# A change to a kernel

A Trainium2 kernel in Tile. Each change is traced through the code before it is run; then its result is given, and at the end why.

## The inputs

From the reference program:

~~~python
D_MODEL = 1024
BATCH = 1
SEQ = 256
DEPTH = 2
DEC_BATCH = 1
DEC_SEQ = 512
PAST_LEN = 128
HEAD_DIM = 64
GRID_W = 64
NA_HEADS = 8
NA_WIN_ROWS = 8
NA_WIN_COLS = 16
NA_QCOLS = 16
NA_KCOLS = 32
GQA_Q_HEADS = 8
GQA_KV_HEADS = 2
AXIAL_THETA = 10000.0
DIFF_HEADS = 8
D_FF = 4 * D_MODEL
ROPE_THETA = 10000.0
Q_BLOCK = 128
NORM_EPS = 1e-6
QK_NORM_EPS = 1e-6
SUBLN_EPS = 1e-5
A_WIDTH = NA_HEADS * HEAD_DIM
B_Q_WIDTH = GQA_Q_HEADS * HEAD_DIM
B_KV_WIDTH = GQA_KV_HEADS * HEAD_DIM
EVEN_IN = 3 * A_WIDTH + B_Q_WIDTH + 2 * B_KV_WIDTH
EVEN_OUT = A_WIDTH + B_Q_WIDTH
EVEN_SPLITS = [A_WIDTH, 2 * A_WIDTH, 3 * A_WIDTH, 3 * A_WIDTH + B_Q_WIDTH,
               3 * A_WIDTH + B_Q_WIDTH + B_KV_WIDTH]
DIFF_WIDTH = 2 * DIFF_HEADS * HEAD_DIM
ODD_IN = 3 * DIFF_WIDTH
ODD_SPLITS = [DIFF_WIDTH, 2 * DIFF_WIDTH]
N_EVEN = (DEPTH + 1) // 2
N_ODD = DEPTH // 2
kernel_name = "hybrid_natten_gqa_diffattn_encoder"
_drawn_inputs = setup_inputs
def setup_inputs(seed: int = 0) -> dict:
    key = jax.random.key(seed)
    ks = jax.random.split(key, 24)
    f32 = jnp.float32
    def normal(k, shape, scale):
        return jax.random.normal(k, shape, dtype=f32) * scale
    def gain(k, shape):
        return 1.0 + 0.02 * jax.random.normal(k, shape, dtype=f32)
    return {
        "x_prompt": normal(ks[0], (BATCH, SEQ, D_MODEL), 1.0),
        "x_sample": normal(ks[1], (DEC_BATCH, DEC_SEQ, D_MODEL), 1.0),
        "ln_mix_e": gain(ks[2], (N_EVEN, D_MODEL)),
        "w_in_e": normal(ks[3], (N_EVEN, D_MODEL, EVEN_IN), D_MODEL ** -0.5),
        "rpb": normal(ks[4], (N_EVEN, NA_HEADS, 2 * NA_WIN_ROWS - 1, 2 * NA_WIN_COLS - 1), 0.02),
        "q_norm_b": gain(ks[5], (N_EVEN, HEAD_DIM)),
        "k_norm_b": gain(ks[6], (N_EVEN, HEAD_DIM)),
        "w_out_e": normal(ks[7], (N_EVEN, EVEN_OUT, D_MODEL), EVEN_OUT ** -0.5),
        "ln_mix_o": gain(ks[8], (N_ODD, D_MODEL)),
        "w_in_o": normal(ks[9], (N_ODD, D_MODEL, ODD_IN), D_MODEL ** -0.5),
        "lambda_q1": normal(ks[10], (N_ODD, HEAD_DIM), 0.1),
        "lambda_k1": normal(ks[11], (N_ODD, HEAD_DIM), 0.1),
        "lambda_q2": normal(ks[12], (N_ODD, HEAD_DIM), 0.1),
        "lambda_k2": normal(ks[13], (N_ODD, HEAD_DIM), 0.1),
        "subln_g": gain(ks[14], (N_ODD, 2 * HEAD_DIM)),
        "w_out_o": normal(ks[15], (N_ODD, DIFF_WIDTH, D_MODEL), DIFF_WIDTH ** -0.5),
        "ln_mlp": gain(ks[16], (DEPTH, D_MODEL)),
        "w_up": normal(ks[17], (DEPTH, D_MODEL, D_FF), D_MODEL ** -0.5),
        "w_down": normal(ks[18], (DEPTH, D_FF, D_MODEL), D_FF ** -0.5),
        "ln_f": gain(ks[19], (D_MODEL,)),
    }
def setup_inputs(seed=0):
    import zlib
    import numpy as np
    out = dict(_drawn_inputs(seed))
    spreads = {}
    factors = {'ln_mix_e': 8.0,
     'rpb': 8.0,
     'q_norm_b': 8.0,
     'k_norm_b': 8.0,
     'ln_mix_o': 5.414,
     'lambda_q1': 200.0,
     'subln_g': 134.715,
     'ln_f': 22.993,
     'lambda_q2': 64.0,
     'lambda_k2': 30.24,
     'ln_mlp': 3.363}
    for name, (base, spread) in spreads.items():
        noise = np.random.default_rng([zlib.crc32(name.encode()), seed]).standard_normal(out[name].shape)
        drawn = base * np.exp(spread * noise) if base else spread * noise
        out[name] = jnp.asarray(drawn.astype(out[name].dtype))
    for name, factor in factors.items():
        out[name] = (out[name] * factor).astype(out[name].dtype)
    return out
~~~

## The kernel

This version passes the check below.

~~~python
import math
from contextlib import ExitStack
import numpy as np
import concourse.bass as bass
import concourse.tile as tile
from concourse import mybir
from concourse.masks import make_identity
from concourse._compat import with_exitstack
F32 = mybir.dt.float32
F32R = mybir.dt.float32r
AF = mybir.ActivationFunctionType
ALU = mybir.AluOpType
AX = mybir.AxisListType
P = 128
D = 1024
KD = D // P
TS = 512
TP = 256
NT = TS + TP
TT = NT // P
HD = 64
FF = 4 * D
NG = 4
GF = FF // P // NG
MASKED = -3.0e38
LAM_INIT = 0.8 - 0.6 * math.exp(-0.3)
SEGS = ((0, TS), (TS, NT))
@with_exitstack
def kernel_body(ctx: ExitStack, tc: tile.TileContext, a: dict, y: bass.AP):
    nc = tc.nc
    cpool = ctx.enter_context(tc.tile_pool(name="cpool", bufs=1))
    wpool = ctx.enter_context(tc.tile_pool(name="wpool", bufs=1))
    xpool = ctx.enter_context(tc.tile_pool(name="xpool", bufs=1))
    spool = ctx.enter_context(tc.tile_pool(name="spool", bufs=8))
    psum = ctx.enter_context(tc.tile_pool(name="psum", bufs=4, space=bass.MemoryType.PSUM))
    dram = ctx.enter_context(tc.tile_pool(name="dram", bufs=1, space=bass.MemoryType.DRAM))
    ident = cpool.tile([P, P], F32, name="ident")
    make_identity(nc, ident)
    ones = cpool.tile([P, 2], F32, name="ones")
    nc.vector.memset(ones, 1.0)
    nhalf = cpool.tile([P, 8], F32, name="nhalf")
    nc.vector.memset(nhalf, -0.5)
    gains = cpool.tile([P, 5, KD], F32, name="gains")
    nc.scalar.dma_start(gains, a["gains"])
    G_E, G_O, G_M0, G_M1, G_F = range(5)
    def ps_tile(tag, name):
        return psum.tile([P, 512], F32, tag=tag, name=name)
    woff = {}
    def wload(src, width, pieces=1):
        off = woff.get(src, 0)
        woff[src] = off + P * width
        raw = wpool.tile([P, 1024], F32, tag="wraw", name="wraw", bufs=3)[:, :width]
        view = a[src][off : off + P * width].rearrange("(p w) -> p w", w=width)
        w = width // pieces
        return raw, [lambda s=slice(i * w, (i + 1) * w): nc.sync.dma_start(raw[:, s], view[:, s]) for i in range(pieces)]
    def wsplit(hi, lo, raw, g, dve=False):
        if g is None:
            nc.scalar.activation(hi, raw, AF.Copy)
            nc.vector.tensor_tensor(out=lo, in0=raw, in1=hi.bitcast(F32), op=ALU.subtract)
            return
        if dve:
            nc.vector.tensor_scalar(hi, raw, g, None, op0=ALU.mult)
        else:
            nc.scalar.activation(hi, raw, AF.Copy, scale=g)
        nc.vector.scalar_tensor_tensor(out=lo, in0=raw, scalar=g, in1=hi.bitcast(F32), op0=ALU.mult, op1=ALU.subtract)
    def whilo(width):
        return (wpool.tile([P, 1024], F32R, tag="whi", name="whi", bufs=4)[:, :width],
                wpool.tile([P, 1024], F32R, tag="wlo", name="wlo", bufs=4)[:, :width])
    def wtile(src, blocks, width):
        raw, loads = wload(src, width)
        loads[0]()
        hi, lo = whilo(width)
        w = width // len(blocks)
        for i, g in enumerate(blocks):
            s = slice(i * w, (i + 1) * w)
            wsplit(hi[:, s], lo[:, s], raw[:, s], g)
        return hi, lo
    def wcol(tiles):
        def col(k, part, c0, w):
            b = (k % 4) * 256 + c0
            return tiles[k // 4][part][:, b : b + w]
        return col
    def gcol(g, k):
        return gains[:, g, k : k + 1]
    def wgroup(src, g):
        return wcol([wtile(src, [gcol(g, 4 * i + j) for j in range(4)], 1024) for i in range(2)])
    def split(src, name):
        hi = xpool.tile([P, NT], F32R, tag="xh", name=f"{name}h", bufs=8)
        lo = xpool.tile([P, NT], F32R, tag="xl", name=f"{name}l", bufs=8)
        nc.scalar.activation(hi, src, AF.Copy)
        nc.vector.tensor_tensor(out=lo, in0=src, in1=hi.bitcast(F32), op=ALU.subtract)
        return hi, lo
    class Norm:
        def __init__(self, temp):
            self.temp = temp
            self.acc = None
            self.n = 0
        def add(self, x, last=5):
            if self.acc is None:
                self.acc = cpool.tile([P, NT], F32, tag="acc", name="acc", bufs=1)
                nc.scalar.activation(self.acc, x, AF.Square)
            else:
                sq = self.temp()
                nc.scalar.activation(sq, x, AF.Square)
                eng = nc.vector if self.n >= last else nc.gpsimd
                eng.tensor_tensor(out=self.acc, in0=self.acc, in1=sq, op=ALU.add)
            self.n += 1
        def rstd(self):
            ss = ps_tile("at", "ss")
            for t in range(TT):
                nc.tensor.matmul(ss[:, 2 * t : 2 * t + 2], self.acc[:, t * P : (t + 1) * P], ones, start=True, stop=True)
            ms = spool.tile([P, TT], F32, tag="ms", name="ms", bufs=2)
            nc.vector.tensor_scalar(ms, ss[:, 0 : 2 * TT : 2], 1.0 / D, 1e-6, op0=ALU.mult, op1=ALU.add)
            rt = cpool.tile([P, TT], F32, tag="rt", name="rt", bufs=2)
            nc.gpsimd.tensor_tensor(out=rt, in0=ms, in1=nhalf[:, :TT], op=ALU.pow)
            return rt
    def spread(rt):
        R = cpool.tile([P, NT], F32, tag="R", name="R", bufs=1)
        for lo_, hi_ in SEGS:
            pb = ps_tile("at", "pb")
            for t in range(lo_ // P, hi_ // P):
                o = t * P - lo_
                nc.tensor.matmul(pb[:, o : o + P], rt[:, t : t + 1].broadcast_to([P, P]), ident, start=True, stop=True)
            nc.vector.tensor_copy(R[:, lo_:hi_], pb[:, : hi_ - lo_])
        return R
    def proj_tok(col, xs, t, ps):
        tk = slice(t * P, (t + 1) * P)
        for k in range(KD):
            xh, xl = xs[k]
            for i, (st, part) in enumerate(((xh, 0), (xh, 1), (xl, 0))):
                nc.tensor.matmul(ps[:, :256], st[:, tk], col(k, part, 0, 256),
                                 start=(k == 0 and i == 0), stop=(k == KD - 1 and i == 2))
            if k % 2 == 1:
                yield
    def proj_feat(lhs, xs, nk, pa, pb):
        for k in range(nk):
            xh, xl = xs[k]
            for i, (part, mv) in enumerate(((0, xh), (0, xl), (1, xh))):
                w = lhs(k, part)
                for ps, (s, e) in ((pa, SEGS[0]), (pb, SEGS[1])):
                    nc.tensor.matmul(ps[:, : e - s], w, mv[:, s:e],
                                     start=(k == 0 and i == 0), stop=(k == nk - 1 and i == 2))
            yield
    def run(gen):
        for _ in gen:
            pass
    class Chain:
        def __init__(self, gens):
            self.it = (None for g in gens for _ in g())
            self.n = 0
            self.due = []
        def later(self, steps, fn):
            self.due.append((self.n + steps, fn))
        def pull(self, to):
            while self.n < to:
                if next(self.it, self) is self:
                    break
                self.n += 1
                while self.due and self.due[0][0] <= self.n:
                    self.due.pop(0)[1]()
        def drain(self):
            self.pull(1 << 30)
            for _, fn in self.due:
                fn()
            self.due = []
    def attention(units, chain, targets):
        prev = None
        n = len(targets) - 1
        for i in range(n):
            a, b = targets[i], targets[i + 1]
            chain.pull(a)
            u = units[i]()
            u[0]()
            chain.pull(a + (b - a) // 2)
            if prev:
                prev[2]()
            chain.pull(b)
            u[1]()
            if prev:
                prev[3]()
            prev = u
        prev[2]()
        prev[3]()
    def evac_halves(pa, pb, fn):
        fn(pa[:, :TS], slice(0, TS))
        fn(pb[:, :TP], slice(TS, NT))
    def scores(out, q, k):
        nc.tensor.matmul(out, q[0], k[0], start=True, stop=False)
        nc.tensor.matmul(out, q[0], k[1], start=False, stop=False)
        nc.tensor.matmul(out, q[1], k[0], start=False, stop=True)
    flip = [0]
    def transposed(pool, blocks, tag, name):
        n = len(blocks)
        pt = ps_tile("at", f"{name}_ps")
        for i, b in enumerate(blocks):
            nc.tensor.transpose(out=pt[:, i * P : (i + 1) * P], in_=b, identity=ident)
        sb = pool.tile([P, 512], F32, tag=tag, name=name)
        flip[0] ^= 1
        if flip[0]:
            nc.vector.tensor_copy(sb[:, : n * P], pt[:, : n * P])
        else:
            nc.scalar.activation(sb[:, : n * P], pt[:, : n * P], AF.Copy)
        return sb
    def o_out(o_tok, pt, o_tile, t):
        nc.tensor.transpose(out=pt, in_=o_tok, identity=ident)
        nc.scalar.activation(o_tile[:, t * P : (t + 1) * P], pt, AF.Copy)
    def pair_norm(pool, pv, l2):
        ri = spool.tile([P, 2], F32, tag="ri", name="ri")
        nc.vector.reciprocal(ri, l2)
        o_tok = pool.tile([P, P], F32, tag="o_tok", name="o_tok", bufs=2)
        nc.vector.tensor_tensor(
            out=o_tok.rearrange("p (a b) -> p a b", b=HD),
            in0=pv[:, :256].rearrange("p (a b) -> p a b", b=HD)[:, 0:4:3, :],
            in1=ri[:, :, None].broadcast_to([P, 2, HD]), op=ALU.mult)
        return o_tok
    def ramp(marks):
        r = [int(round(m0 + (m1 - m0) * i / TT)) for m0, m1 in zip(marks, marks[1:]) for i in range(TT)]
        return r + [marks[-1]]
    def xo_tile(name):
        return xpool.tile([P, NT], F32, tag="xo", name=name, bufs=9)
    def even_attention():
        es = ExitStack()
        ap = es.enter_context(tc.tile_pool(name="eattn", bufs=2))
        xs, loads = [], []
        nm = Norm(lambda: ap.tile([P, NT], F32, tag="v", name="sq", bufs=3))
        raws, x0s = [], []
        for i in range(2):
            raw, ld = wload("w_in_e", 1024, 2)
            raws.append(raw)
            for j in range(2):
                loads.append(ld[j])
                for k in (4 * i + 2 * j, 4 * i + 2 * j + 1):
                    x0 = xo_tile("x0")
                    x0s.append(x0)
                    loads.append(lambda x0=x0, k=k: nc.sync.dma_start(x0, a["xT"][:, k, :]))
        for ld in loads:
            ld()
        w0 = [whilo(1024) for _ in range(2)]
        for k in range(KD):
            c = slice((k % 4) * 256, (k % 4) * 256 + 256)
            wsplit(w0[k // 4][0][:, c], w0[k // 4][1][:, c], raws[k // 4][:, c], gcol(G_E, k), True)
            xs.append(split(x0s[k], "x"))
            nm.add(x0s[k], 6)
        col0 = wcol(w0)
        rt = nm.rstd()
        ropeE = xo_tile("ropeE").rearrange("p (a t d) -> p a t d", a=2, d=HD)
        nc.scalar.dma_start(ropeE, a["ropeE"])
        qkg = ap.tile([P, 4, HD], F32, tag="qkg", name="qkg", bufs=1)
        nc.scalar.dma_start(qkg, a["qkg"])
        tabs = []
        for i, sc in ((0, HD ** -0.5), (1, 1.0)):
            tb = ropeE if i else xo_tile("tabq").rearrange("p (a t d) -> p a t d", a=2, d=HD)
            for j in range(2):
                nc.vector.scalar_tensor_tensor(
                    out=tb[:, j], in0=ropeE[:, j], scalar=sc,
                    in1=qkg[:, 2 * i + j, None, :].broadcast_to([P, TT, HD]), op0=ALU.mult, op1=ALU.mult)
            tabs.append(tb)
        def norm_rope(ps, nh, t, tab):
            w = nh * HD
            r = rt[:, t : t + 1]
            work = xo_tile("work")
            t0, t1, t2 = (work[:, i * 256 : i * 256 + w] for i in range(3))
            nc.scalar.activation(t0, ps, AF.Square, scale=r)
            ss = spool.tile([P, 4], F32, tag="ss", name="ss")[:, :nh]
            nc.vector.tensor_reduce(out=ss, in_=t0.rearrange("p (h d) -> p h d", d=HD), axis=AX.X, op=ALU.add)
            nc.vector.tensor_scalar(ss, ss, 1.0 / HD, 1e-6, op0=ALU.mult, op1=ALU.add)
            rn = spool.tile([P, 4], F32, tag="rn", name="rn")[:, :nh]
            nc.gpsimd.tensor_tensor(out=rn, in0=ss, in1=nhalf[:, :nh], op=ALU.pow)
            nc.vector.tensor_tensor(out=t1.rearrange("p (h d) -> p h d", d=HD), in0=ps.rearrange("p (h d) -> p h d", d=HD),
                                    in1=tab[:, 0, t, None, :].broadcast_to([P, nh, HD]), op=ALU.mult)
            xv = ps.rearrange("p (h a b d) -> p h a b d", a=2, b=2, d=16)
            tv = t2.rearrange("p (h a b d) -> p h a b d", a=2, b=2, d=16)
            bv = tab[:, 1, t, :].rearrange("p (a b d) -> p a b d", a=2, b=2, d=16)
            for b in range(2):
                nc.vector.tensor_tensor(
                    out=tv[:, :, :, b, :], in0=xv[:, :, :, 1 - b, :],
                    in1=bv[:, None, :, b, :].broadcast_to([P, nh, 2, 16]), op=ALU.mult)
            nc.vector.tensor_tensor(out=t1, in0=t1, in1=t2, op=ALU.add)
            nc.vector.tensor_scalar(rn, rn, r, None, op0=ALU.mult)
            for h in range(nh):
                c = slice(h * HD, (h + 1) * HD)
                nc.scalar.activation(t0[:, c], t1[:, c], AF.Copy, scale=rn[:, h : h + 1])
            return t0
        def put_T(o, dst, t):
            pt = ps_tile("at", "qkT")
            for i, d in enumerate(dst):
                c = slice(i * P, (i + 1) * P)
                tk = slice(t * P, (t + 1) * P)
                nc.tensor.transpose(out=pt[:, c], in_=o[:, c], identity=ident)
                nc.scalar.activation(d[:, 0, tk], pt[:, c], AF.Copy)
                nc.vector.tensor_tensor(out=d[:, 1, tk], in0=pt[:, c], in1=d[:, 0, tk].bitcast(F32), op=ALU.subtract)
        def qk(name):
            return ap.tile([P, 2, NT], F32R, tag="qk", name=name, bufs=7)
        kT, gv, gq, nv, nqk = [], [], {}, {}, {}
        def proj_kv():
            col = col0
            kT.append(qk("gk"))
            gv.append(ap.tile([P, 9, P], F32, tag="v", name="gv", bufs=3))
            for t in range(TT):
                ps = ps_tile("mm" if t < 4 else "at", "kvp")
                yield from proj_tok(col, xs, t, ps)
                nc.scalar.activation(gv[0][:, t, :], ps[:, P:256], AF.Copy, scale=rt[:, t : t + 1])
                o = norm_rope(ps[:, :P], 2, t, tabs[1])
                chain.later(9, lambda o=o, t=t: put_T(o, kT[:1], t))
        def proj_q(s):
            col = wgroup("w_in_e", G_E)
            for j in range(2):
                gq[2 * s + j] = qk(f"gq{2 * s + j}")
            for t in range(TT):
                ps = ps_tile("mm", "qp")
                yield from proj_tok(col, xs, t, ps)
                o = norm_rope(ps[:, :256], 4, t, tabs[0])
                chain.later(9, lambda o=o, t=t: put_T(o, [gq[2 * s], gq[2 * s + 1]], t))
        def gqa_unit(j, t):
            if t == 0:
                o[j] = xo_tile("go")
            q, k, v, o_tile = gq[j], kT[0], gv[0], o[j]
            tk = slice(t * P, (t + 1) * P)
            k0, nk = (0, 4) if t < 4 else (TS, 2)
            ks = slice(k0, k0 + nk * P)
            l2 = spool.tile([P, 2], F32, tag="l2", name="l2")
            es_, pts, st = [], [], {}
            def f_s():
                for h in range(2):
                    hp = slice(h * HD, (h + 1) * HD)
                    s = ps_tile("at", "gs")[:, : nk * P]
                    scores(s, (q[hp, 0, tk], q[hp, 1, tk]), (k[hp, 0, ks], k[hp, 1, ks]))
                    m = spool.tile([P, 1], F32, tag="m", name="m")
                    nc.vector.tensor_reduce(out=m, in_=s, axis=AX.X, op=ALU.max, negate=True)
                    e = ap.tile([P, 512], F32, tag="e", name="ge", bufs=3)
                    nc.scalar.activation(e[:, : nk * P], s, AF.Exp, bias=m, scale=1.0, accum_out=l2[:, h : h + 1])
                    es_.append(e)
            def f_t():
                for h in range(2):
                    pts.append(transposed(ap, [es_[h][:, i * P : (i + 1) * P] for i in range(nk)], "pt", "gpt"))
            def f_v():
                pv = ps_tile("at", "gpv")
                for h in range(2):
                    for i in range(nk):
                        nc.tensor.matmul(pv[:, h * P : (h + 1) * P], pts[h][:, i * P : (i + 1) * P],
                                         v[:, k0 // P + i, :], start=(i == 0), stop=(i == nk - 1))
                st["o"], st["pv"] = pair_norm(ap, pv, l2), pv
            def f_o():
                o_out(st["o"], st["pv"][:, 256:384], o_tile, t)
            return f_s, f_t, f_v, f_o
        def proj_v(n):
            col = wgroup("w_in_e", G_E)
            vs = [ap.tile([P, 9, P], F32, tag="v", name=f"nv{2 * n + j}", bufs=3) for j in range(2)]
            nv[2 * n], nv[2 * n + 1] = vs
            for t in range(TT):
                ps = ps_tile("mm", "vp")
                yield from proj_tok(col, xs, t, ps)
                for j in range(2):
                    nc.scalar.activation(vs[j][:, t, :], ps[:, j * P : (j + 1) * P], AF.Copy, scale=rt[:, t : t + 1])
            for v in vs:
                nc.sync.dma_start(v[0:64, 6:9, :], v[64:128, 0:3, :])
                nc.sync.dma_start(v[64:128, 6:9, :], v[0:64, 1:4, :])
        Rs = []
        def proj_pair(p):
            if not Rs:
                Rs.append(spread(rt))
            R = Rs[0]
            col = wgroup("w_in_e", G_E)
            nqk[p] = []
            for j, sc in ((0, HD ** -0.5), (1, 1.0)):
                d = qk(f"n{p}_{j}")
                nqk[p].append(d)
                pa, pb = ps_tile("mm", "npa"), ps_tile("mm", "npb")
                yield from proj_feat(lambda k, part: col(k, part, j * P, P), xs, KD, pa, pb)
                tmp = xo_tile("ntmp")
                def ev(ps, s):
                    nc.vector.scalar_tensor_tensor(out=tmp[:, s], in0=ps, scalar=sc, in1=R[:, s], op0=ALU.mult, op1=ALU.mult)
                evac_halves(pa, pb, ev)
                nc.scalar.activation(d[:, 0], tmp, AF.Copy)
                nc.vector.tensor_tensor(out=d[:, 1], in0=tmp, in1=d[:, 0].bitcast(F32), op=ALU.subtract)
        BAND = (0, 64, 192, 256)
        VT = ((0, 1), (6, 7), (7, 8), (2, 3), (4, 5), (4, 5))
        BI = (0, 1, 1, 2, 3, 4)
        nbias = {}
        def na_unit(p, t):
            if t == 0:
                o[4 + p] = xo_tile("no")
            q, k = nqk[p]
            v, o_tile = nv[p], o[4 + p]
            if BI[t] not in nbias or nbias[BI[t]][0] != p:
                b = ap.tile([P, 2, 256], F32, tag="nbias", name="nbias", bufs=3)
                nc.sync.dma_start(b, a["bias"][p, BI[t]])
                nbias[BI[t]] = (p, b)
            bias = nbias[BI[t]][1]
            tk = slice(t * P, (t + 1) * P)
            k0 = BAND[t] if t < 4 else TS
            ks = slice(k0, k0 + 256)
            l2 = spool.tile([P, 2], F32, tag="l2", name="l2")
            st = {}
            def f_s():
                s = ps_tile("at", "ns")
                e = st["e"] = ap.tile([P, 512], F32, tag="e", name="ne", bufs=3)
                for h in range(2):
                    hp = slice(h * HD, (h + 1) * HD)
                    c = slice(h * 256, (h + 1) * 256)
                    scores(s[:, c], (q[hp, 0, tk], q[hp, 1, tk]), (k[hp, 0, ks], k[hp, 1, ks]))
                    m = spool.tile([P, 1], F32, tag="m", name="m")
                    nc.vector.tensor_tensor_reduce(out=e[:, c], in0=s[:, c], in1=bias[:, h], scale=-1.0,
                                                   scalar=3.4e38, op0=ALU.add, op1=ALU.min, accum_out=m)
                    nc.scalar.activation(e[:, c], e[:, c], AF.Exp, bias=m, scale=-1.0, accum_out=l2[:, h : h + 1])
            def f_t():
                st["pt"] = transposed(ap, [st["e"][:, i * P : (i + 1) * P] for i in range(4)], "pt", "npt")
            def f_v():
                pv, pt = ps_tile("at", "npv"), st["pt"]
                for h in range(2):
                    for i in range(2):
                        nc.tensor.matmul(pv[:, h * P : (h + 1) * P], pt[:, (2 * h + i) * P : (2 * h + i + 1) * P],
                                         v[:, VT[t][i], :], start=(i == 0), stop=(i == 1))
                st["o"], st["pv"] = pair_norm(ap, pv, l2), pv
            def f_o():
                o_out(st["o"], st["pv"][:, 256:384], o_tile, t)
            return f_s, f_t, f_v, f_o
        o = [None] * 8
        x = [None] * KD
        G = lambda f, *args: lambda: f(*args)
        chain = Chain([proj_kv, G(proj_q, 0), G(proj_q, 1), G(proj_v, 0), G(proj_pair, 0), G(proj_pair, 1),
                       G(proj_v, 1), G(proj_pair, 2), G(proj_pair, 3),
                       lambda: out_proj("w_out_e", o, None, lambda m: a["xT"][:, m, :], x, 0)])
        units = [G(gqa_unit, j, t) for j in range(4) for t in range(TT)]
        units += [G(na_unit, p, t) for p in range(4) for t in range(TT)]
        attention(units, chain, ramp((52, 74, 92, 110, 126, 142, 174, 196, 232)))
        chain.drain()
        return o, x, es
    def odd_attention(xs, nm, sg, spill):
        es = ExitStack()
        ap = es.enter_context(tc.tile_pool(name="oattn", bufs=2))
        rope = ap.tile([P, 2, TT, 2, HD // 2], F32, tag="ropeO", name="ropeO", bufs=1)
        nc.scalar.dma_start(rope, a["ropeO"])
        lam = ap.tile([P, 4, HD], F32, tag="lam", name="lam", bufs=1)
        nc.scalar.dma_start(lam, a["lam"])
        lprod = ap.tile([P, 2, HD], F32, tag="lprod", name="lprod", bufs=1)
        nc.vector.tensor_tensor(out=lprod, in0=lam[:, 0:4:2, :], in1=lam[:, 1:4:2, :], op=ALU.mult)
        lsum = ap.tile([P, 2], F32, tag="lsum", name="lsum", bufs=1)
        nc.vector.tensor_reduce(out=lsum, in_=lprod, axis=AX.X, op=ALU.add)
        lexp = ap.tile([P, 2], F32, tag="lexp", name="lexp", bufs=1)
        nc.scalar.activation(lexp, lsum, AF.Exp)
        neglam = ap.tile([P, 1], F32, tag="neglam", name="neglam", bufs=1)
        nc.vector.tensor_scalar(neglam, lexp[:, 1:2], lexp[:, 0:1], LAM_INIT, op0=ALU.subtract, op1=ALU.subtract)
        rt = nm.rstd()
        vs, qks = {}, {}
        def proj_v(n):
            col = wgroup("w_in_o", G_O)
            v = vs[n] = ap.tile([P, TT, 256], F32, tag="v", name=f"dv{n}", bufs=2)
            for t in range(TT):
                ps = ps_tile("mm", "dvp")
                yield from proj_tok(col, xs, t, ps)
                nc.scalar.activation(v[:, t, :], ps[:, :256], AF.Copy, scale=rt[:, t : t + 1])
        def put_T(o, d, t):
            pt = ps_tile("at", "dqkT")
            tk = slice(t * P, (t + 1) * P)
            for i in range(2):
                nc.tensor.transpose(out=pt[:, i * P : (i + 1) * P], in_=o[:, i * P : (i + 1) * P], identity=ident)
            v = pt[:, :256].rearrange("p (a b) -> p a b", b=P)
            nc.scalar.activation(d[0][:, :, tk], v, AF.Copy)
            nc.vector.tensor_tensor(out=d[1][:, :, tk], in0=v, in1=d[0][:, :, tk].bitcast(F32), op=ALU.subtract)
        def proj_qk(h):
            col = wgroup("w_in_o", G_O)
            d = qks[h] = [ap.tile([P, 2, NT], F32R, tag="qk", name=f"d{h}_{i}", bufs=6) for i in range(2)]
            for t in range(TT):
                ps = ps_tile("mm", "dqk")
                yield from proj_tok(col, xs, t, ps)
                r = rt[:, t : t + 1]
                t1 = ap.tile([P, 256], F32, tag="t1", name="t1", bufs=2)
                t2 = ap.tile([P, 256], F32, tag="t2", name="t2", bufs=2)
                for g in range(2):
                    c = slice(g * P, (g + 1) * P)
                    for tt, j in ((t1, 0), (t2, 1)):
                        nc.vector.scalar_tensor_tensor(
                            out=tt[:, c].rearrange("p (a d) -> p a d", d=32),
                            in0=ps[:, c].rearrange("p (a d) -> p a d", d=32), scalar=r,
                            in1=rope[:, j, t, g, None, :].broadcast_to([P, 4, 32]), op0=ALU.mult, op1=ALU.mult)
                o = ap.tile([P, 256], F32, tag="rope_o", name="rope_o", bufs=3)
                ov = o.rearrange("p (g c b d) -> p b g c d", g=2, c=2, b=2)
                v1 = t1.rearrange("p (g b c d) -> p b g c d", g=2, b=2, c=2)
                v2 = t2.rearrange("p (g b c d) -> p b g c d", g=2, b=2, c=2)
                nc.gpsimd.tensor_tensor(out=ov[:, 0], in0=v1[:, 0], in1=v2[:, 1], op=ALU.subtract)
                nc.gpsimd.tensor_tensor(out=ov[:, 1], in0=v1[:, 1], in1=v2[:, 0], op=ALU.add)
                chain.later(4, lambda o=o, t=t: put_T(o, d, t))
        def diff_unit(h, t):
            if t == 0:
                o[h] = xo_tile("do")
            hi, lo = qks[h]
            v, o_tile = vs[h // 2], o[h]
            vc = slice((h % 2) * P, (h % 2) * P + P)
            tk = slice(t * P, (t + 1) * P)
            k0, nk = (0, 4) if t < 4 else (TS, 2)
            ks = slice(k0, k0 + nk * P)
            l2 = spool.tile([P, 2], F32, tag="l2", name="l2")
            ri = spool.tile([P, 2], F32, tag="ri", name="ri")
            st = {}
            def f_s():
                es_ = []
                for c in range(2):
                    hp = slice(c * HD, (c + 1) * HD)
                    s = ps_tile("at", "ds")[:, : nk * P]
                    scores(s, (hi[hp, 0, tk], lo[hp, 0, tk]), (hi[hp, 1, ks], lo[hp, 1, ks]))
                    m = spool.tile([P, 1], F32, tag="m", name="m")
                    nc.vector.tensor_reduce(out=m, in_=s, axis=AX.X, op=ALU.max, negate=True)
                    e = ap.tile([P, 512], F32, tag="e", name="de", bufs=4)[:, : nk * P]
                    nc.scalar.activation(e, s, AF.Exp, bias=m, scale=1.0, accum_out=l2[:, c : c + 1])
                    es_.append(e)
                nc.vector.reciprocal(ri, l2)
                cf = spool.tile([P, 1], F32, tag="cf", name="cf")
                nc.vector.scalar_tensor_tensor(out=cf, in0=ri[:, 1:2], scalar=l2[:, 0:1], in1=neglam, op0=ALU.mult, op1=ALU.mult)
                nc.vector.scalar_tensor_tensor(out=es_[0], in0=es_[1], scalar=cf, in1=es_[0], op0=ALU.mult, op1=ALU.add)
                st["e"] = es_[0]
            def f_t():
                st["pt"] = transposed(ap, [st["e"][:, i * P : (i + 1) * P] for i in range(nk)], "pt", "dpt")
            def f_v():
                pt = st["pt"]
                st["pv"] = ps_tile("at", "dpv")
                pv = st["pv"][:, :P]
                for i in range(nk):
                    nc.tensor.matmul(pv, pt[:, i * P : (i + 1) * P], v[:, k0 // P + i, vc], start=(i == 0), stop=(i == nk - 1))
                od = ap.tile([P, P], F32, tag="od", name="od", bufs=2)
                nc.scalar.activation(od, pv, AF.Copy, scale=ri[:, 0:1])
                sq = ap.tile([P, P], F32, tag="odq", name="odq", bufs=1)
                ss = spool.tile([P, 1], F32, tag="ss", name="ss")
                nc.scalar.activation(sq, od, AF.Square, accum_out=ss)
                nc.vector.tensor_scalar(ss, ss, 1.0 / P, 1e-5, op0=ALU.mult, op1=ALU.add)
                rn = spool.tile([P, 1], F32, tag="rn", name="rn")
                nc.gpsimd.tensor_tensor(out=rn, in0=ss, in1=nhalf[:, :1], op=ALU.pow)
                st["o"] = ap.tile([P, P], F32, tag="o_tok", name="o_tok", bufs=2)
                nc.vector.tensor_scalar(st["o"], od, rn[:, 0:1], None, op0=ALU.mult)
            def f_o():
                o_out(st["o"], st["pv"][:, P:256], o_tile, t)
            return f_s, f_t, f_v, f_o
        o = [None] * 8
        x = [None] * KD
        G = lambda f, *args: lambda: f(*args)
        order = []
        for h in range(8):
            order += [G(proj_v, h // 2)] * (h % 2 == 0) + [G(proj_qk, h)]
        chain = Chain(order + [lambda: out_proj("w_out_o", o, sg[:, 0:1], lambda m: spill[:, m, :], x, 0)])
        units = [G(diff_unit, h, t) for h in range(8) for t in range(TT)]
        attention(units, chain, ramp((54, 90, 126, 162, 198, 234, 270, 306, 336)))
        chain.drain()
        return o, x, es
    def out_proj(src, o, gain, xsrc, x, part):
        ks = range(0, 6) if part == 0 else range(6, 8)
        nk = len(ks)
        os_ = [split(o[k], "o") for k in ks]
        for m in range(KD):
            if part == 0:
                hi, lo = wtile(src, [gain], nk * P)
                base = 0
            else:
                if m % 4 == 0:
                    hi, lo = wtile(src, [gain], 4 * nk * P)
                base = (m % 4) * nk * P
            pa, pb = ps_tile("mm", "opa"), ps_tile("mm" if part == 0 else "at", "opb")
            yield from proj_feat(lambda k, prt: (hi, lo)[prt][:, base + k * P : base + (k + 1) * P], os_, nk, pa, pb)
            if part == 0:
                x[m] = xo_tile("x1")
                nc.sync.dma_start(x[m], xsrc(m))
            xm = x[m]
            evac_halves(pa, pb, lambda ps, s: nc.vector.tensor_tensor(out=xm[:, s], in0=ps, in1=xm[:, s], op=ALU.add))
    def split_norm(x, pool):
        nm = Norm(lambda: pool.tile([P, NT], F32, tag="sq", name="sq", bufs=1))
        xs = []
        for m in range(KD):
            xs.append(split(x[m], "x"))
            nm.add(x[m])
        return xs, nm
    def mlp(layer, x, xs, nm, mp):
        g = G_M0 + layer
        R = spread(nm.rstd())
        nxt, nn = [], Norm(lambda: mp.tile([P, NT], F32, tag="sq", name="sq", bufs=1))
        for grp in range(NG):
            hs = []
            for fp in range(GF // 2):
                col = wgroup("w_up", g)
                for f in range(2):
                    pa, pb = ps_tile("mm", "upa"), ps_tile("at", "upb")
                    run(proj_feat(lambda k, part: col(k, part, f * P, P), xs, KD, pa, pb))
                    av = mp.tile([P, NT], F32, tag="av", name="av", bufs=2)
                    evac_halves(pa, pb, lambda ps, s: nc.vector.scalar_tensor_tensor(
                        out=av[:, s], in0=ps, scalar=0.0, in1=R[:, s], op0=ALU.max, op1=ALU.mult))
                    nc.scalar.activation(av, av, AF.Square)
                    hh = mp.tile([P, NT], F32R, tag="hh", name="hh", bufs=10)
                    hl = mp.tile([P, NT], F32R, tag="hl", name="hl", bufs=10)
                    nc.scalar.activation(hh, av, AF.Copy)
                    nc.vector.tensor_tensor(out=hl, in0=av, in1=hh.bitcast(F32), op=ALU.subtract)
                    hs.append((hh, hl))
            for mq in range(KD // 2):
                ws = [wtile("w_down", [None], 1024) for _ in range(2)]
                for mi in range(2):
                    m = 2 * mq + mi
                    pa, pb = ps_tile("mm", "dna"), ps_tile("at", "dnb")
                    run(proj_feat(lambda k, part: ws[k // 4][part][:, (k % 4) * 256 + mi * P : (k % 4) * 256 + mi * P + P],
                              hs, GF, pa, pb))
                    xm = x[m]
                    evac_halves(pa, pb, lambda ps, s: nc.vector.tensor_tensor(out=xm[:, s], in0=ps, in1=xm[:, s], op=ALU.add))
                    if grp == NG - 1:
                        if layer == 0:
                            nxt.append(split(xm, "x"))
                        nn.add(xm)
        return nxt, nn
    o, x, es = even_attention()
    run(out_proj("w_out_e", o, None, None, x, 1))
    es.close()
    ms = ExitStack()
    mp = ms.enter_context(tc.tile_pool(name="mlp0", bufs=2))
    xs, nm = split_norm(x, mp)
    xs, nm = mlp(0, x, xs, nm, mp)
    spill = dram.tile([P, KD, NT], F32, name="spill")
    for m in range(KD):
        nc.sync.dma_start(spill[:, m, :], x[m])
    ms.close()
    sg = cpool.tile([P, 1], F32, name="sg")
    nc.scalar.dma_start(sg, a["subln"])
    nc.vector.tensor_scalar(sg, sg, 1.0 - LAM_INIT, None, op0=ALU.mult)
    o, x, es = odd_attention(xs, nm, sg, spill)
    run(out_proj("w_out_o", o, sg[:, 0:1], None, x, 1))
    es.close()
    mp = ctx.enter_context(tc.tile_pool(name="mlp1", bufs=2))
    xs, nm = split_norm(x, mp)
    _, nm = mlp(1, x, xs, nm, mp)
    R = spread(nm.rstd())
    for k in range(KD):
        yt = mp.tile([P, NT], F32, tag="av", name="yt", bufs=2)
        nc.vector.scalar_tensor_tensor(out=yt, in0=x[k], scalar=gains[:, G_F, k : k + 1], in1=R, op0=ALU.mult, op1=ALU.mult)
        nc.sync.dma_start(y[:, k, :], yt)
def _rope(pos, dim):
    inv = np.float32(1.0) / np.power(10000.0, np.arange(0, dim, 2, dtype=np.float32) / np.float32(dim), dtype=np.float64).astype(np.float32)
    ang = (pos.astype(np.float32)[:, None] * inv[None, :]).astype(np.float64)
    return np.cos(ang).astype(np.float32), np.sin(ang).astype(np.float32)
def _orders():
    ps = np.arange(TS).reshape(8, 64).T.reshape(-1)
    pp = np.arange(TP).reshape(4, 64).T.reshape(-1)
    return ps, pp
def _tok(tab):
    return np.ascontiguousarray(np.moveaxis(tab.reshape(TT, P, *tab.shape[1:]), 0, 1))
def _bias(rpb):
    out = np.full((8, P, 5, 256), MASKED, dtype=rpb.dtype)
    def fill(i, qrow, qcol, krow, kcol):
        win0 = np.clip(qcol - 8, 0, 48)[:, None]
        ok = (kcol[None] >= win0) & (kcol[None] < win0 + 16)
        dr = np.where(ok, krow[None] - qrow[:, None] + 7, 0)
        dc = np.where(ok, kcol[None] - qcol[:, None] + 15, 0)
        out[:, :, i, :] = np.where(ok[None], rpb[:, dr, dc], out[:, :, i, :])
    q, k = np.arange(P), np.arange(256)
    for i, (blk, band) in enumerate(((0, 0), (1, 8), (3, 32))):
        fill(i, q % 8, 16 * blk + q // 8, k % 8, band + k // 8)
    for i in range(2):
        fill(3 + i, q % 4, 32 * i + q // 4, k % 4, k // 4)
    return out.reshape(4, 2, P, 5, 256).transpose(0, 3, 2, 1, 4)
def _blk(w, cols):
    w = w[:, cols].reshape(2, 4, P, -1)
    return np.ascontiguousarray(w.transpose(0, 2, 1, 3)).reshape(-1)
def _layout(i):
    r = np.arange
    pos_s, pos_p = _orders()
    x = np.concatenate([i["x_sample"][0][pos_s], i["x_prompt"][0][pos_p]], 0)
    d = {"xT": np.ascontiguousarray(x.T.reshape(KD, P, NT).transpose(1, 0, 2))}
    g = np.stack([i["ln_mix_e"][0], i["ln_mix_o"][0], i["ln_mlp"][0], i["ln_mlp"][1], i["ln_f"]])
    d["gains"] = np.ascontiguousarray(g.reshape(5, KD, P).transpose(2, 0, 1))
    heads = np.concatenate([[j, j + 4] for j in range(4)])
    hcols = lambda base, hs: np.concatenate([base + h * HD + r(HD) for h in hs])
    we = i["w_in_e"][0]
    parts = [_blk(we, 2048 + r(256))]
    parts += [_blk(we, hcols(1536, heads[4 * s : 4 * s + 4])) for s in range(2)]
    vpart = lambda n: _blk(we, 1024 + n * 256 + r(256))
    npart = lambda p: _blk(we, np.concatenate([p * P + r(P), 512 + p * P + r(P)]))
    parts += [vpart(0), npart(0), npart(1), vpart(1), npart(2), npart(3)]
    d["w_in_e"] = np.concatenate(parts)
    wo = i["w_in_o"][0]
    halves = r(P).reshape(2, 2, 32).transpose(1, 0, 2).reshape(-1)
    parts = []
    for h in range(8):
        if h % 2 == 0:
            parts.append(_blk(wo, 2048 + h * P + r(256)))
        parts.append(_blk(wo, np.concatenate([h * P + halves, 1024 + h * P + halves])))
    d["w_in_o"] = np.concatenate(parts)
    def out_layout(w):
        w = w.reshape(8, P, KD, P)
        p0 = w[:6].transpose(2, 1, 0, 3).reshape(-1)
        p1 = w[6:].reshape(2, P, 2, 4, P).transpose(2, 1, 3, 0, 4).reshape(-1)
        return np.concatenate([p0, p1])
    wx = i["w_out_e"][0]
    d["w_out_e"] = out_layout(np.concatenate([wx[hcols(512, heads)], wx[:512]], 0))
    d["w_out_o"] = out_layout(i["w_out_o"][0])
    wu = i["w_up"].reshape(2, 2, 4, P, FF // 256, 256)
    d["w_up"] = wu.transpose(0, 4, 1, 3, 2, 5).reshape(-1)
    wd = i["w_down"].reshape(2, NG, 2, 4, P, D // 256, 256)
    d["w_down"] = wd.transpose(0, 1, 5, 2, 4, 3, 6).reshape(-1)
    d["bias"] = _bias(i["rpb"][0])
    rep = lambda v: np.broadcast_to(v, (P, *v.shape))
    sw = np.concatenate([r(16, 32), r(0, 16), r(48, 64), r(32, 48)])
    gq, gk = i["q_norm_b"][0], i["k_norm_b"][0]
    d["qkg"] = rep(np.stack([gq, gq[sw], gk, gk[sw]]))
    d["lam"] = rep(np.stack([i["lambda_q1"][0], i["lambda_k1"][0], i["lambda_q2"][0], i["lambda_k2"][0]]))
    d["subln"] = i["subln_g"][0][:, None]
    pos = np.concatenate([pos_s, pos_p])
    cr, sr = _rope(pos // 64, 32)
    cc, sc = _rope(pos % 64, 32)
    ca = np.concatenate([cr, cr, cc, cc], 1)
    sa = np.concatenate([-sr, sr, -sc, sc], 1)
    d["ropeE"] = np.stack([_tok(ca), _tok(sa)], 1)
    c1, s1 = _rope(pos, HD)
    sc8 = np.float32(HD ** -0.5)
    d["ropeO"] = np.stack([_tok(np.stack([t * sc8, t], 1)) for t in (c1, s1)], 1)
    return d
def kernel(**inputs):
    import concourse.bacc as _bacc
    from concourse.bass_utils import run_bass_kernel_spmd as _run
    lay = _layout({k: np.asarray(v) for k, v in inputs.items()})
    nc = _bacc.Bacc("TRN2", target_bir_lowering=False, num_devices=1)
    arrays, aps = {}, {}
    for name, v in lay.items():
        v = np.ascontiguousarray(v)
        arrays[f"in_{name}_dram"] = v
        aps[name] = nc.dram_tensor(f"in_{name}_dram", v.shape, mybir.dt.from_np(v.dtype), kind="ExternalInput").ap()
    y = nc.dram_tensor("out_0_dram", (P, KD, NT), F32, kind="ExternalOutput").ap()
    with tile.TileContext(nc) as tc:
        kernel_body(tc, aps, y)
    res = _run(nc, [arrays], core_ids=[0]).results[0]["out_0_dram"]
    yt = res.transpose(2, 1, 0).reshape(NT, D)
    pos_s, pos_p = _orders()
    ys, yp = np.empty((1, TS, D), yt.dtype), np.empty((1, TP, D), yt.dtype)
    ys[0, pos_s] = yt[:TS]
    yp[0, pos_p] = yt[TS:]
    return yp, ys
~~~

## The check

Each version is built for the chip and then run in the instruction-level simulator with its race detector on. The run must end, and the outputs must be finite and agree with the reference within bounds. A version can fail by a data race, a semaphore race, a deadlock, NaN or inf, wrong values, a read of memory that it has not written, or a refusal by the build. The simulator fills memory that was never written with NaN and refuses most reads of bytes that still belong to an earlier tile. Tile gives a tile its slot at its first write; tiles of one tag take their slots in the order in which the code first writes them, while other ready work may be reordered; a deadlock over slots is found when the kernel is built.

## Change 1, to the kernel above

~~~diff
--- before.py
+++ after.py
@@ -184,10 +184,13 @@
     def evac_halves(pa, pb, fn):
         fn(pa[:, :TS], slice(0, TS))
         fn(pb[:, :TP], slice(TS, NT))
-    def scores(out, q, k):
-        nc.tensor.matmul(out, q[0], k[0], start=True, stop=False)
-        nc.tensor.matmul(out, q[0], k[1], start=False, stop=False)
-        nc.tensor.matmul(out, q[1], k[0], start=False, stop=True)
+    def scores(name, n, q, k, qs, ks):
+        out = [ps_tile("at", name)[:, :n] for _ in range(2)]
+        for i, (a_, b_) in enumerate(((0, 0), (0, 1), (1, 0))):
+            for h in range(2):
+                hp = slice(h * HD, (h + 1) * HD)
+                nc.tensor.matmul(out[h], q(a_, hp, qs), k(b_, hp, ks), start=i == 0, stop=i == 2)
+        return out
     flip = [0]
     def transposed(pool, blocks, tag, name):
         n = len(blocks)
@@ -283,10 +286,11 @@
             return t0
         def put_T(o, dst, t):
             pt = ps_tile("at", "qkT")
-            for i, d in enumerate(dst):
-                c = slice(i * P, (i + 1) * P)
-                tk = slice(t * P, (t + 1) * P)
+            cs = [slice(i * P, (i + 1) * P) for i in range(len(dst))]
+            tk = slice(t * P, (t + 1) * P)
+            for c in cs:
                 nc.tensor.transpose(out=pt[:, c], in_=o[:, c], identity=ident)
+            for c, d in zip(cs, dst):
                 nc.scalar.activation(d[:, 0, tk], pt[:, c], AF.Copy)
                 nc.vector.tensor_tensor(out=d[:, 1, tk], in0=pt[:, c], in1=d[:, 0, tk].bitcast(F32), op=ALU.subtract)
         def qk(name):
@@ -321,10 +325,8 @@
             l2 = spool.tile([P, 2], F32, tag="l2", name="l2")
             es_, pts, st = [], [], {}
             def f_s():
-                for h in range(2):
-                    hp = slice(h * HD, (h + 1) * HD)
-                    s = ps_tile("at", "gs")[:, : nk * P]
-                    scores(s, (q[hp, 0, tk], q[hp, 1, tk]), (k[hp, 0, ks], k[hp, 1, ks]))
+                ss = scores("gs", nk * P, lambda i, hp, s: q[hp, i, s], lambda i, hp, s: k[hp, i, s], tk, ks)
+                for h, s in enumerate(ss):
                     m = spool.tile([P, 1], F32, tag="m", name="m")
                     nc.vector.tensor_reduce(out=m, in_=s, axis=AX.X, op=ALU.max, negate=True)
                     e = ap.tile([P, 512], F32, tag="e", name="ge", bufs=3)
@@ -393,14 +395,12 @@
             l2 = spool.tile([P, 2], F32, tag="l2", name="l2")
             st = {}
             def f_s():
-                s = ps_tile("at", "ns")
+                ss = scores("ns", 256, lambda i, hp, s: q[hp, i, s], lambda i, hp, s: k[hp, i, s], tk, ks)
                 e = st["e"] = ap.tile([P, 512], F32, tag="e", name="ne", bufs=3)
-                for h in range(2):
-                    hp = slice(h * HD, (h + 1) * HD)
+                for h, s in enumerate(ss):
                     c = slice(h * 256, (h + 1) * 256)
-                    scores(s[:, c], (q[hp, 0, tk], q[hp, 1, tk]), (k[hp, 0, ks], k[hp, 1, ks]))
                     m = spool.tile([P, 1], F32, tag="m", name="m")
-                    nc.vector.tensor_tensor_reduce(out=e[:, c], in0=s[:, c], in1=bias[:, h], scale=-1.0,
+                    nc.vector.tensor_tensor_reduce(out=e[:, c], in0=s, in1=bias[:, h], scale=-1.0,
                                                    scalar=3.4e38, op0=ALU.add, op1=ALU.min, accum_out=m)
                     nc.scalar.activation(e[:, c], e[:, c], AF.Exp, bias=m, scale=-1.0, accum_out=l2[:, h : h + 1])
             def f_t():
@@ -484,7 +484,7 @@
         def diff_unit(h, t):
             if t == 0:
                 o[h] = xo_tile("do")
-            hi, lo = qks[h]
+            d = qks[h]
             v, o_tile = vs[h // 2], o[h]
             vc = slice((h % 2) * P, (h % 2) * P + P)
             tk = slice(t * P, (t + 1) * P)
@@ -495,10 +495,8 @@
             st = {}
             def f_s():
                 es_ = []
-                for c in range(2):
-                    hp = slice(c * HD, (c + 1) * HD)
-                    s = ps_tile("at", "ds")[:, : nk * P]
-                    scores(s, (hi[hp, 0, tk], lo[hp, 0, tk]), (hi[hp, 1, ks], lo[hp, 1, ks]))
+                ss = scores("ds", nk * P, lambda i, hp, s: d[i][hp, 0, s], lambda i, hp, s: d[i][hp, 1, s], tk, ks)
+                for c, s in enumerate(ss):
                     m = spool.tile([P, 1], F32, tag="m", name="m")
                     nc.vector.tensor_reduce(out=m, in_=s, axis=AX.X, op=ALU.max, negate=True)
                     e = ap.tile([P, 512], F32, tag="e", name="de", bufs=4)[:, : nk * P]
~~~

### Trace

1. The hunks in order.
- `scores`: now takes two `"at"` PSUM tiles itself, `out[0]` and `out[1]`, each `[:, :n]`, and interleaves the three matmuls of head 0 and head 1. Touches tag `"at"` (4 slots, one bank each), flags `start`/`stop`, partitions `hp`.
- Even `put_T`: all transposes into `pt` first, then the ScalarE and VectorE reads of `pt[:, c]`. Touches one `"at"` tile and `qk` tiles.
- `gqa_unit.f_s`: calls the new `scores` with lambdas over `q`, `k`; loops over `ss`.
- `na_unit.f_s`: one `"ns"` tile with two 256-column halves becomes two tiles of 256 columns; `in0=s`.
- `diff_unit`: `hi, lo = qks[h]` becomes `d = qks[h]`.
- `diff_unit.f_s`: calls `scores` with `d[i][hp, 0, s]` and `d[i][hp, 1, s]`.

2. Operands of `scores`. The pairs `(a_, b_)` are (0,0), (0,1), (1,0), the same products as before: q hi·k hi, q hi·k lo, q lo·k hi. In `gqa_unit`, `q(a_, hp, qs)` is `q[hp, a_, tk]` and `k(b_, hp, ks)` is `k[hp, b_, ks]`. For t=0: `tk`=0:128, `ks`=0:512, n=512, lhsT [64,128], rhs [64,512], out [128,512], one full bank. For t=5: `tk`=640:768, `ks`=512:768, n=256, out [128,256]. In `na_unit`, t=1 gives `ks`=64:320 and t=3 gives 256:512, both width 256, equal to n. Does the lambda's `s` clash with the loop's `s`? It is a parameter of the lambda, so it is local. Shapes and indices agree.

3. `diff_unit` operands. `proj_qk` builds `qks[h]` as a list of two `[P, 2, NT]` tiles; `put_T` writes hi into `d[0][:, :, tk]` and lo into `d[1][:, :, tk]`, with middle index 0 for q and 1 for k. So `d[0][hp, 0, tk]` is the old `hi[hp, 0, tk]`, `d[1][hp, 0, tk]` the old `lo[hp, 0, tk]`, and `d[i][hp, 1, ks]` the key parts. No other line of `diff_unit` names `hi` or `lo`. The name `d` is local to `diff_unit`. The bytes read are those written by `put_T` for head h, at the same program point as before.

4. Written-bits under interleaving. Issue order: out0 start, out1 start, out0 add, out1 add, out0 stop, out1 stop. Does out1's start clear the bits of out0? The Trainium skill, PSUM — Partial Sum Buffer, states that a first matmul clears the bits only in the 2 KiB bank that holds its output, over the quadrants written. `ps_tile` allocates `[P, 512]` F32, 2048 bytes per partition, a whole bank, and both tiles are live together, so they hold different banks even when n=256. Each group opens with `start=i == 0` on its own tile and covers exactly the columns later accumulated. Had the `na_unit` halves stayed in one bank, this order would have lost a partial sum; `out = [ps_tile("at", name)[:, :n] for _ in range(2)]` closes that.

5. Row tiles. Head 0 reads partitions 0:64 and head 1 reads 64:128, so neighbouring matmuls on TensorE now sit in different row tiles and can overlap. The same page warns that two writes from different row tiles into one bank collide. Here h=0 always writes `out[0]` and h=1 always `out[1]`: separate banks. The three writes into one tile come from one row tile. TensorE's neighbours before and after write other live tiles, or a reused slot that Tile hands out only after the release of its earlier tile.

6. Slots of `"at"`, four in all. Program order in `attention` for trip i: pull, `u[0]` (f_s, two tiles A, B), pull, `prev[2]` (pv tile), pull, `u[1]` (f_t), `prev[3]` (writes into the existing pv). Both A and B are now first written before either is read. Is there a point where the fifth first write waits on an instruction that comes later? Holders across steps: only pv, from `prev[2]` to `prev[3]`. At f_s of trip i, pv of unit i−2 had its last access in `prev[3]` of trip i−1, earlier in program order. Other `"at"` tiles (`qkT`, `pb` in `spread`, `gpt_ps`) have writers and readers emitted in one call. `kvp` for t=4,5 uses `"at"` across yields, but `proj_kv` spans 6×4=24 steps and the first target is 52, so it ends before unit 0. `out_proj` part 0 uses `"mm"` for both tiles. So at f_s every earlier `"at"` tile has all its accesses earlier in the program, and A and B need 2 of 4 slots.

7. Release of A and B. In `gqa_unit` A is freed by the reduce and the Exp into `e`, B likewise; both are emitted right after `scores`. The `e` tag has 3 slots; the two `e` tiles of unit i−1 are read in f_t of trip i−1, before f_s of trip i. Those transposes need `"at"` slots, taken earlier in tag order than A and B. In `na_unit` one `e` tile serves both halves; A and B are each freed by one `tensor_tensor_reduce`, which needs `bias`, loaded on `nc.sync` before f_s. In `diff_unit` `e` has 4 slots and two per unit. At `u[1]`: pv held, plus two `gpt_ps` tiles in sequence, A and B already releasable: peak of unreleasable tiles is pv plus one. First trip (`prev` None) and last (`prev[2]()`, `prev[3]()` after the loop) hold fewer. Every wait points backward, so no cycle forms.

8. PSUM space. Tags remain `"mm"` and `"at"`, 4 banks each, 8 banks. The extra `"ns"` tile shares the tag and adds none. SBUF allocations are unchanged.

9. `na_unit` reads. `in0=s` is [128,256] in PSUM, one PSUM input, `in1=bias[:, h]` in SBUF, `out=e[:, c]` with c=0:256 then 256:512. All 256 columns of `s` are written by its group. VectorE may read A while TensorE finishes B, in another bank. All 512 columns of `e` are written before f_t reads four blocks.

10. Even `put_T`. For `kT[:1]`, `cs`=[0:128]: one transpose, identical to before. For q, `cs`=[0:128, 128:256]: two transposes into one bank, then reads. The second transpose clears bits, not data, and nothing accumulates into `pt`; the skill page notes that transposes packed in a bank are fine for that reason. `o` is `t0`, 256 wide for nh=4, so `o[:, 128:256]` is written. `zip(cs, dst)` keeps block i with `dst[i]`. ScalarE and VectorE both read the bank; Tile serializes accesses of two engines to one bank of a tile, and the subtract also depends on `d[:, 0, tk]` from the Copy.

11. Weighing. The arithmetic order inside each accumulation group is unchanged, so values should match. No slot cycle, no unwritten read and no added space turned up. The riskiest new access is the interleaved pair of open groups from different row tiles; the line allocating two whole-bank tiles in `scores` closes both the bit clearing and the bank collision. The version is expected to pass.

Verdict before the run: it passes the check (chance of passing: 92 in 100).

### Result

The version passed the check.

## Why change 1 passed

A near version failed with a data race:

~~~text
PsumBankConflict: PSUM bank conflict (core 0): PE WRITE(ns_2592) and the earlier PE WRITE(ns_2592) both use PSUM bank 0, partitions 0-31, and nothing orders them: the earlier instruction is PE instruction #1284 and engine PE is only synchronized with PE instructions through #1264. PSUM collision: two Tensor Engine matmuls from different row tiles (stationary operands at SBUF partitions 0 and 64, tiling mode 64x128) write the same PSUM bank quadrant (partitions 0-127 and 0-127) without ordering. The PE array runs different row tiles of one tiling mode concurrently; on trn2 this is NRT error 1004 (PSUM_COLLISION) at 4 or more fp32 columns per matmul and silently wrong sums at 1-2 columns.
[cut]
~~~

From that version to this one (the hunks that bear on the fault; 3 others are left out):

~~~diff
--- before.py
+++ after.py
@@ -185,8 +185,11 @@
         fn(pa[:, :TS], slice(0, TS))
         fn(pb[:, :TP], slice(TS, NT))
-    def scores(out, q, k):
-        nc.tensor.matmul(out, q[0], k[0], start=True, stop=False)
-        nc.tensor.matmul(out, q[0], k[1], start=False, stop=False)
-        nc.tensor.matmul(out, q[1], k[0], start=False, stop=True)
+    def scores(name, n, q, k, qs, ks):
+        out = [ps_tile("at", name)[:, :n] for _ in range(2)]
+        for i, (a_, b_) in enumerate(((0, 0), (0, 1), (1, 0))):
+            for h in range(2):
+                hp = slice(h * HD, (h + 1) * HD)
+                nc.tensor.matmul(out[h], q(a_, hp, qs), k(b_, hp, ks), start=i == 0, stop=i == 2)
+        return out
     flip = [0]
     def transposed(pool, blocks, tag, name):
@@ -395,14 +396,10 @@
             st = {}
             def f_s():
-                s = ps_tile("at", "ns")
+                ss = scores("ns", 256, lambda i, hp, s: q[hp, i, s], lambda i, hp, s: k[hp, i, s], tk, ks)
                 e = st["e"] = ap.tile([P, 512], F32, tag="e", name="ne", bufs=3)
-                for h in range(2):
-                    hp = slice(h * HD, (h + 1) * HD)
-                    c = slice(h * 256, (h + 1) * 256)
-                    scores(s[:, c], (q[hp, 0, tk], q[hp, 1, tk]), (k[hp, 0, ks], k[hp, 1, ks]))
-                for h in range(2):
+                for h, s in enumerate(ss):
                     c = slice(h * 256, (h + 1) * 256)
                     m = spool.tile([P, 1], F32, tag="m", name="m")
-                    nc.vector.tensor_tensor_reduce(out=e[:, c], in0=s[:, c], in1=bias[:, h], scale=-1.0,
+                    nc.vector.tensor_tensor_reduce(out=e[:, c], in0=s, in1=bias[:, h], scale=-1.0,
                                                    scalar=3.4e38, op0=ALU.add, op1=ALU.min, accum_out=m)
                     nc.scalar.activation(e[:, c], e[:, c], AF.Exp, bias=m, scale=-1.0, accum_out=l2[:, h : h + 1])
~~~

The weakest place is `scores`. Head 0 reads partitions 0:64 and head 1 reads 64:128, so their matmuls run in different row tiles, and the new loop alternates them. The Trainium skill, PSUM — Partial Sum Buffer, states that different row tiles must not write one bank at the same time, and the message agrees. The line `out = [ps_tile("at", name)[:, :n] for _ in range(2)]` gives each head its own `[P, 512]` F32 tile, 2048 bytes per partition, a whole bank.

The near version kept one `s = ps_tile("at", "ns")` and called `scores(s[:, c], ...)` for both heads back to back, with the readers moved to a second `for h in range(2):`. The message names this: two PE writes of `ns_2592` in bank 0, stationary operands at partitions 0 and 64, with nothing ordering them.

The original kernel also shares one `"ns"` tile. There the `tensor_tensor_reduce` reading `s[:, c]` of head 0 stands between the two groups. It waits for head 0's matmuls, and head 1's writes likely wait for it as a same-bank access of another engine.

Separate banks also keep head 1's `start` from clearing head 0's written-bits under the interleaved order; that failure is not run.

On a chip. No chip run of this version is shown, and a pass in the simulator leaves that open.

The trace in hindsight. Step 5 decided it: writes from row tiles at partitions 0:64 and 64:128 go to `out[0]` and `out[1]`, separate banks, which is exactly what the near version lacked. Step 4 closed the bit clearing with the same line. The result settles the slot question of steps 6 and 7, since the build found no cycle over the four `"at"` slots. Steps 5 and 10 rested on Tile's slot release and its ordering of two engines on one bank, which no printed kernel line shows; the race detector raised nothing there, which settles the simulator's view only.

To carry over. When score matmuls of heads on different partition ranges (0:64 and 64:128) are issued back to back or interleaved, check that each row tile writes its own PSUM tile. Where they share a bank, check whether the change moves away a read by another engine that stood between them.
